# A change to a kernel

A Trainium2 kernel in raw Bass. Each change is traced through the code before it is run; then its result is given, and at the end why.

## The inputs

From the reference program:

~~~python
D_MODEL = 1024
BATCH = 1
SEQ = 1024
DEPTH = 1
MEM_LEN = 256
CONV_CH = D_MODEL // 4
CONV_K = 3
DIFF_HEADS = 4
DIFF_QK_DIM = D_MODEL // 16
DIFF_V_DIM = 2 * DIFF_QK_DIM
MEM_HEADS = 4
MEM_HEAD_DIM = D_MODEL // 16
DIFF_QK_TOTAL = DIFF_HEADS * 2 * DIFF_QK_DIM
DIFF_V_TOTAL = DIFF_HEADS * DIFF_V_DIM
MEM_TOTAL = MEM_HEADS * MEM_HEAD_DIM
IN_WIDTH = 3 * CONV_CH + 2 * DIFF_QK_TOTAL + DIFF_V_TOTAL + MEM_TOTAL
MIX_WIDTH = CONV_CH + DIFF_V_TOTAL + MEM_TOTAL
IN_SPLITS = (CONV_CH, 2 * CONV_CH, 3 * CONV_CH,
             3 * CONV_CH + DIFF_QK_TOTAL,
             3 * CONV_CH + 2 * DIFF_QK_TOTAL,
             3 * CONV_CH + 2 * DIFF_QK_TOTAL + DIFF_V_TOTAL)
N_BUCKETS = 32
MAX_DISTANCE = 128
Q_BLOCK = 128
N_EXPERTS = 32
TOP_K = 4
D_EXPERT = D_MODEL
SWIGLU_ALPHA = 1.702
SWIGLU_LIMIT = 7.0
EXPERT_BLOCK = 128
EPS = 1e-5
NEG = -1e30
kernel_name = "hymba_conv_diffattn_mem_moe_block"
_drawn_inputs = setup_inputs
def setup_inputs(seed: int = 0) -> dict:
    key = jax.random.key(seed)
    ks = jax.random.split(key, 20)
    f32 = jnp.float32
    L, D = DEPTH, D_MODEL
    nrm = lambda k, shape, s: jax.random.normal(k, shape, f32) * s
    gain = lambda k, shape: 1.0 + 0.01 * jax.random.normal(k, shape, f32)
    return {
        "x": jax.random.normal(ks[0], (BATCH, SEQ, D), f32),
        "mem": jax.random.normal(ks[1], (BATCH, MEM_LEN, D), f32),
        "rel_bias": nrm(ks[2], (N_BUCKETS, DIFF_HEADS), 0.5),
        "attn_norm_g": gain(ks[3], (L, D)),
        "w_mix_in": nrm(ks[4], (L, D, IN_WIDTH), D ** -0.5),
        "conv_w": nrm(ks[5], (L, CONV_K, CONV_CH), CONV_K ** -0.5),
        "lambda_qk": nrm(ks[6], (L, 4, DIFF_QK_DIM), 0.1),
        "diff_subln_g": gain(ks[7], (L, DIFF_V_DIM)),
        "mem_norm_g": gain(ks[8], (L, D)),
        "w_mem_kv": nrm(ks[9], (L, D, 2 * MEM_TOTAL), D ** -0.5),
        "w_mix_out": nrm(ks[10], (L, MIX_WIDTH, D), MIX_WIDTH ** -0.5),
        "ffn_norm_g": gain(ks[11], (L, D)),
        "router_w": nrm(ks[12], (L, D, N_EXPERTS), D ** -0.5),
        "router_b": nrm(ks[13], (L, N_EXPERTS), 0.01),
        "w_gate_up": nrm(ks[14], (L, N_EXPERTS, D, 2 * D_EXPERT), D ** -0.5),
        "b_gate_up": nrm(ks[15], (L, N_EXPERTS, 2 * D_EXPERT), 0.01),
        "w_down": nrm(ks[16], (L, N_EXPERTS, D_EXPERT, D), D_EXPERT ** -0.5),
        "b_down": nrm(ks[17], (L, N_EXPERTS, D), 0.01),
        "final_norm_g": gain(ks[18], (D,)),
    }
def setup_inputs(seed=0):
    import zlib
    import numpy as np
    out = dict(_drawn_inputs(seed))
    spreads = {}
    factors = {'diff_subln_g': 19.639,
     'mem_norm_g': 23.475,
     'b_gate_up': 34.859,
     'b_down': 118.953,
     'final_norm_g': 193.134,
     'ffn_norm_g': 5.739,
     'router_b': 19.197}
    for name, (base, spread) in spreads.items():
        noise = np.random.default_rng([zlib.crc32(name.encode()), seed]).standard_normal(out[name].shape)
        drawn = base * np.exp(spread * noise) if base else spread * noise
        out[name] = __import__('jax').numpy.asarray(drawn.astype(out[name].dtype))
    for name, factor in factors.items():
        out[name] = (out[name] * factor).astype(out[name].dtype)
    return out
~~~

## The kernel

This version passes the check below. Parts that the changes do not touch are left out, as marked.

~~~python
import math
from contextlib import ExitStack
import numpy as np
import concourse.bass as bass
from concourse import mybir
f32 = mybir.dt.float32
f32r = mybir.dt.float32r
bf16 = mybir.dt.bfloat16
i32 = mybir.dt.int32
u32 = mybir.dt.uint32
ALU = mybir.AluOpType
ACT = mybir.ActivationFunctionType
AX = mybir.AxisListType
P = 128
D = 1024
S = 1024
KD = D // P
NT = S // P
HALF = 512
MEM = 256
HEADS = 4
QK = 64
VD = 128
UW = 256
EXPERTS = 32
TOPK = 4
BUCKETS = 32
MAX_DISTANCE = 128
EPS = 1e-5
NEG = -1e30
LAM_INIT = 0.8 - 0.6 * math.exp(-0.3 * 0)
ALPHA = 1.702
LIMIT = 7.0
SCALE = QK ** -0.5
SLOTS = 12
PHASE1_SLOTS = 4
GU_UNITS = 8
DOWN_UNITS = 4
CAP = 384
BLOCKS = CAP // P
MAX_ITEMS = EXPERTS + S * TOPK // CAP
ENTRIES = MAX_ITEMS + 2
SIZES = [128, 144, 160, 176, 192, 224, 256, 288, 320, 352, 384]
LIST = EXPERTS * S
LIST_PAD = P
ROWS = S + P
LINE = S + P
def distance_one_hot():
    n = np.arange(S - 1, -1, -1, dtype=np.int32)
    exact = BUCKETS // 2
    nf = np.maximum(n, 1).astype(np.float32)
    large = exact + (np.log(nf / np.float32(exact)) / np.float32(math.log(MAX_DISTANCE / exact))
                     * np.float32(BUCKETS - exact)).astype(np.int32)
    bucket = np.where(n < exact, n, np.minimum(large, BUCKETS - 1))
    return (np.arange(BUCKETS)[:, None] == bucket[None, :]).astype(np.float32)
def hymba_kernel(nc, a, out):
    ctx = ExitStack()
    with ctx:
        def sb(name, shape, dt=f32):
            return ctx.enter_context(nc.sbuf_tensor(name, shape, dt))
        def sem(name):
            return ctx.enter_context(nc.semaphore(name))
        line_d = nc.dram_tensor("bias_line", (HEADS, LINE), f32, kind="Internal").ap()
        h_d = nc.dram_tensor("normed_rows", (ROWS, D), f32, kind="Internal").ap()
        acc_d = nc.dram_tensor("residual_rows", (ROWS, D), f32, kind="Internal").ap()
        list_d = nc.dram_tensor("expert_lists", (LIST + LIST_PAD, 2), f32, kind="Internal").ap()
        with ExitStack() as early_ctx:
            def early_sb(name, shape):
                return early_ctx.enter_context(nc.sbuf_tensor(name, shape, f32r))
            w_lo_r = early_sb("w_lo", [P, SLOTS, KD * UW])
            hT_hi = early_sb("hT_hi", [P, KD, S])
            hT_lo_r = early_sb("hT_lo", [P, KD, S])
            early_sb("mem_there", [P, 3072])
            w_hi_r = early_sb("w_hi", [P, 2, KD * UW])
        ring = sb("weight_ring", [P, SLOTS, KD * UW])
# ... lines 76 to 78 left out
        r_mem = sb("region_mem", [P, 3072])
        work = sb("work", [P, 6144])
        def slot(s):
            return ring[:, s, :].rearrange("p (k c) -> p k c", k=KD)
        def home(u):
            return (u + PHASE1_SLOTS) % SLOTS
        def arrived(u, it):
            before = 4 if home(u) < PHASE1_SLOTS else 0
            return it * 16 + 16 * (before + 1)
        def x_tile(t):
            return ring[:, 4 + t // 2, D * (t % 2):D * (t % 2) + D]
        def hT_lo(k):
            return hT_lo_r[:, k, :]
        def w_hi(u):
            return w_hi_r[:, u % 2, :]
        def w_lo(u):
            return w_lo_r[:, u % PHASE1_SLOTS, :]
# ... lines 96 to 100 left out
        memT = ring[:, 11, :].rearrange("p (k t) -> p k t", t=MEM)
        o_all = r_v[:, :].rearrange("p (i n) -> p i n", i=NT)
        v_rows = ring[:, 8:10, :].rearrange("p s n -> p (s n)").rearrange("p (t n) -> p t n", t=NT)
        master = r_bias[:, :].rearrange("p (h y) -> p h y", h=HEADS)
        qmT = r_mem[:, 0:2048].rearrange("p (c t) -> p c t", t=S)
        kmT = r_mem[:, 2048:2560].rearrange("p (c t) -> p c t", t=MEM)
        vm = r_mem[:, 2560:3072].rearrange("p (m n) -> p m n", m=2)
        wk = work[:, :].rearrange("p (s n) -> p s n", n=1024)
# ... lines 109 to 117 left out
        ident = sb("ident", [P, P])
# ... lines 119 to 122 left out
        attn_g, mem_g = (vecT[:, 8 * n:8 * n + 8] for n in range(2))
# ... lines 124 to 136 left out
        line = wk[0:HEADS, 5, :]
        line_neg = sb("line_neg", [HEADS, P])
# ... lines 139 to 142 left out
        ssq = sb("ssq", [P, 10])
# ... lines 144 to 149 left out
        d_neg = sb("d_neg", [P, 2, 2])
        d_sum = sb("d_sum", [P, 2, 2])
# ... lines 152 to 190 left out
        ps = ctx.enter_context(nc.psum_tensor("ps", [P, 8, 512], f32))
# ... lines 192 to 221 left out
        w_out = a["w_mix_out"][0].rearrange("(k p) n -> p k n", p=P)
        units = [w_in[:, :, UW * u:UW * u + UW] for u in range(10)]
        units += [w_kv[:, :, UW * u:UW * u + UW] for u in range(2)]
        units += [w_out[:, :, UW * u:UW * u + UW] for u in range(4)]
        groups = []
        for u in range(10):
            if u == 3:
                groups += [(-1, "line", n, 0) for n in range(2)]
            if u == 6:
                groups += [(-1, "bgu", 0, 0), (-1, "bdn", 0, 0)]
            if u in (7, 8):
                groups += [(u, "v", t, 0) for t in range(0, NT, 2)]
            else:
# ... lines 235 to 238 left out
        def group_dest(g):
            u, kind, x, half = groups[g]
            if kind == "v":
                return v_rows[:, x:x + 2, UW * (u - 7):UW * (u - 7) + UW]
            if kind == "line":
                return line[:, 512 * x:512 * x + 512]
            if kind == "rev":
                return master[:, x, HALF * half:HALF * half + HALF]
            if kind == "bgu":
                return bguT[:, :, :].rearrange("p e m -> p (e m)")
            if kind == "bdn":
                return bdnT[:, :, :].rearrange("p e m -> p (e m)")
            if kind == "km":
                return kmT
            if kind == "vm":
                return vm
            if u in wide:
                return wide[u][:, x, HALF * half:HALF * half + HALF]
            to, first = (qT, 3) if u < 5 else (kT, 5)
            return to[:, 2 * (u - first) + x, HALF * half:HALF * half + HALF]
        def group_source(g):
            bank = ps[:, g % 8, :]
            kind = groups[g][1]
            if kind in ("v", "km", "vm"):
                return bank.rearrange("p (a n) -> p a n", a=2)
            return {"line": bank[0:HEADS, :], "bdn": bank[:, 0:256]}.get(kind, bank)
        NG = len(groups)
        first_of = {kind: min(g for g in range(NG) if groups[g][1] == kind) for kind in ("line", "bgu", "rev")}
        last_of = [max(g for g in range(NG) if groups[g][0] == u) for u in range(12)]
        conv_ready = max(g for g in range(NG) if groups[g][0] in (0, 1, 2))
        def for_size(eng, kind, body, low=0, high=len(SIZES) + 1):
            if high - low == 1:
                body(SIZES[low] if low < len(SIZES) else 0)
                return
            mid = (low + high) // 2
            with eng.If(kind < mid + 1):
                for_size(eng, kind, body, low, mid)
            with eng.Else():
                for_size(eng, kind, body, mid, high)
        DOT_LINKS = 14
        CONV_LINKS = DOT_LINKS + 11
        block = ctx.enter_context(nc.Block())
        @block.sync
        def _(sp):
            x_v = a["x"][0]
            mem_v = a["mem"][0]
            def load_x(t):
                src = x_v[P * t:P * t + P, :] if t < NT else mem_v[P * (t - NT):P * (t - NT) + P, :]
                sp.dma_start(x_tile(t), src).then_inc(s_x[t], 16)
            def load_unit(n):
                if n >= PHASE1_SLOTS:
                    sp.wait_ge(s["proj_done"], last_of[n - PHASE1_SLOTS] + 1)
                sp.dma_start(slot(n % PHASE1_SLOTS), units[n]).then_inc(s_w[n % PHASE1_SLOTS], 16)
# ... lines 292 to 298 left out
                load_unit(n)
            sp.dma_start(lam_in, a["lambda_qk"][0].rearrange("a d -> (a d)").partition_broadcast(P)).then_inc(s["small_in"], 16)
            sp.dma_start(sub_g[:, :], a["diff_subln_g"][0].partition_broadcast(P)).then_inc(s["small_in"], 16)
            sp.dma_start(rel[:, :], a["rel_bias"]).then_inc(s["small_in"], 16)
            sp.dma_start(router_w[:, :, :], a["router_w"][0].rearrange("(k p) e -> p k e", p=P)).then_inc(s["small_in"], 16)
            sp.dma_start(router_b[:, :], a["router_b"][0].partition_broadcast(P)).then_inc(s["small_in"], 16)
            sp.wait_ge(s["x_turned"], 10)
            sp.dma_start(bgu_rows, a["b_gate_up"][0].rearrange("(g e) (m p) -> (e m) g p", g=4, p=P)).then_inc(s["mem_bias_in"], 16)
            sp.dma_start(bdn_rows, a["b_down"][0].rearrange("(g e) (m p) -> (e m) g p", g=2, p=P)).then_inc(s["mem_bias_in"], 16)
            sp.dma_start(one_hot, a["distance_one_hot"]).then_inc(s["mem_bias_in"], 16)
            for n in range(4, 6):
                load_unit(n)
            assert first_of["line"] % 2 == 0
            sp.wait_ge(s["proj_act"], first_of["line"] // 2 + 1)
            sp.wait_ge(s["proj_dve"], first_of["line"] // 2 + 1)
            sp.dma_start(line_d[:, 0:S], line).then_inc(s["line_out"], 16)
            sp.wait_ge(s["consts_made"], 1)
            sp.dma_start(line_d[:, S:LINE], line_neg[:, :]).then_inc(s["line_out"], 16)
            for n in range(6, 14):
                load_unit(n)
# ... lines 319 to 325 left out
            def unit_source(e, u):
                if u < GU_UNITS:
                    col = D * (u % 2) + UW * (u // 2)
                    w = w_gu
                else:
                    col = UW * (u - GU_UNITS)
                    w = w_dn
                return w[:, bass.ds(e, 1), :, col:col + UW].rearrange("p e k n -> p (e k) n")
            def load_first(u):
                sp.dma_start(slot(home(u)), unit_source(0, u)).then_inc(s_w[home(u)], 16)
# ... lines 336 to 390 left out
        def _(pool):
            pool.memset(ident[:, :], 0.0).then_inc(s["pool_chain"], 1)
            pool.wait_ge(s["pool_chain"], 1)
            pool.affine_select(out=ident[:, :], in_=ident[:, :], compare_op=ALU.not_equal, fill=1.0, base=0,
                               pattern=[[-1, P]], channel_multiplier=1).then_inc(s["ident_made"], 1)
            pool.memset(eps[:, :], EPS).then_inc(s["ident_made"], 1)
            pool.memset(blank[:, :, :], 0.0).then_inc(s["pool_chain"], 1)
            pool.memset(zeros, 0.0).then_inc(s["pool_chain"], 1)
            pool.wait_ge(s["pool_chain"], 3)
            pool.iota(blank.bitcast(i32)[:, :, 0], pattern=[[0, 2], [1, P]], base=S, channel_multiplier=0).then_inc(s["pool_chain"], 1)
            pool.wait_ge(s["pool_chain"], 4)
            pool.dma_start(list_d[0:LIST, :].rearrange("(p n) two -> p n two", p=P), blank).then_inc(s["lists_blank"], 16)
            pool.dma_start(list_d[LIST:LIST + LIST_PAD, :].rearrange("(a n) two -> a n two", a=1), blank[0:1, 0:P, :]).then_inc(s["lists_blank"], 16)
            z4 = zeros.unsqueeze(1).broadcast_to((P, 4, 256))
            pool.dma_start(h_d[S:ROWS, :].rearrange("p (a n) -> p a n", a=4), z4).then_inc(s["lists_blank"], 16)
            pool.dma_start(acc_d[S:ROWS, :].rearrange("p (a n) -> p a n", a=4), z4).then_inc(s["lists_blank"], 16)
            pool.memset(rev[:, :], 0.0).then_inc(s["pool_chain"], 1)
            pool.memset(ones_b[:, :], 1.0).then_inc(s["pool_chain"], 1)
            pool.memset(line_neg[:, :], NEG).then_inc(s["pool_chain"], 1)
            pool.iota(iota_ei[:, :], pattern=[[1, EXPERTS]], base=0, channel_multiplier=0).then_inc(s["pool_chain"], 1)
            pool.iota(iota_pi[:, :], pattern=[[0, 1]], base=-1, channel_multiplier=1).then_inc(s["pool_chain"], 1)
            pool.iota(pay.bitcast(i32)[:, :, :, 0], pattern=[[P, NT], [0, TOPK]], base=0, channel_multiplier=1).then_inc(s["pool_chain"], 1)
            pool.wait_ge(s["pool_chain"], 10)
            pool.affine_select(out=rev[:, :], in_=rev[:, :], compare_op=ALU.not_equal, fill=1.0, base=1 - P,
                               pattern=[[1, P]], channel_multiplier=1).then_inc(s["pool_chain"], 1)
            pool.affine_select(out=tri[:, :], in_=ones_b[:, :], compare_op=ALU.is_gt, fill=0.0, base=0,
                               pattern=[[1, P]], channel_multiplier=-1).then_inc(s["pool_chain"], 1)
            pool.tensor_copy(iota_e[:, :], iota_ei[:, :]).then_inc(s["pool_chain"], 1)
            pool.tensor_copy(iota_p[:, :], iota_pi[:, :]).then_inc(s["pool_chain"], 1)
            pool.wait_ge(s["pool_chain"], 14)
            pool.nop().then_inc(s["consts_made"], 1)
            for i in range(NT):
# ... lines 423 to 433 left out
            def load_list(first):
                pool.dma_start(idx_next[:, :, :], list_d[first, :].rearrange("(b p) two -> p b two", p=P))\
                    .then_inc(s["idx_in"], 16)
            def gather(entry):
                size = pool.value_load(table[2:3, entry], min_val=0, max_val=CAP + 1)
                for b in range(BLOCKS):
                    with pool.If(size > P * b + 1):
                        pool.indirect_dma_start(
                            xg[:, b, :], None, h_d[:, :],
                            bass.IndirectOffsetOnAxis(ap=idx_next.bitcast(i32)[:, b, 0:1], axis=0)).then_inc(s_gather[b], 16)
                    with pool.Else():
                        pool.dma_start(nothing[0:1, 2 * b, :], ident[0:1, 0:16]).then_inc(s_gather[b], 16)
# ... lines 446 to 455 left out
            with pool.Fori(0, MAX_ITEMS + 1) as it:
# ... lines 457 to 468 left out
                with pool.If(size_last > 0):
                    for b in range(BLOCKS):
# ... lines 471 to 479 left out
                        with pool.Else():
                            pool.dma_start(nothing[0:1, 2 * b + 1, :], ident[0:1, 0:16]).then_inc(s_scatter[b], 16)
                    for b in range(BLOCKS):
                        pool.wait_ge(s_scatter[b], it * 16 + 16)
# ... lines 484 to 486 left out
                with pool.If(size_now > 0):
                    pool.tensor_copy(idx_last[:, :, :], idx_now[:, :, :]).then_inc(s["pool_chain"], 1)
                    pool.wait_ge(s["pool_chain"], it + 15)
                    pool.sem_inc(s["pool_waited"], 1)
                    pool.tensor_copy(idx_now[:, :, :], idx_next[:, :, :]).then_inc(s["idx_moved"], 1)
        @block.tensor
        def _(pe):
            def mm(o, l, r, first, last):
                return pe.matmul(o, l, r, start=first, stop=last)
            pe.wait_ge(s["ident_made"], 1)
            pe.wait_ge(s["vecs_in"], 48)
            pe.transpose(ps[:, 0, 0:22], vecs[:, :], ident[0:22, 0:22]).then_inc(s["vecT_ps"], 1)
            for t in range(10):
                pe.wait_ge(s["x_normed"], t + 1)
                if t == 0:
                    pe.wait_ge(s["vecT_made"], 1)
                if t in (4, 8):
                    pe.wait_ge(s["h_act"], 2 * t)
                    pe.wait_ge(s["h_dve"], 2 * t)
                for k in range(KD):
                    last = pe.transpose(ps[:, k, P * (t % 4):P * (t % 4) + P], x_tile(t)[:, P * k:P * k + P], ident[:, :])
                last.then_inc(s["x_turned"], 1)
            for g in range(NG):
                u, kind, x, half = groups[g]
# ... lines 511 to 515 left out
                    pe.wait_ge(s["consts_made"], 1)
                if 0 <= u < 10:
                    pe.wait_ge(s["w_split"], u + 1)
                elif u >= 0:
                    pe.wait_ge(s_w[u % PHASE1_SLOTS], 16 * (u // PHASE1_SLOTS + 1))
                if g == 0:
                    pe.wait_ge(s["h_act"], 20)
                    pe.wait_ge(s["h_dve"], 20)
                if g >= 8:
                    pe.wait_ge(s["proj_act"] if g % 2 == 0 else s["proj_dve"], g // 2 - 3)
                w = slot(u % PHASE1_SLOTS)
                bank = ps[:, g % 8, :]
                pair = bank.rearrange("p (a n) -> p a n", a=2)
                if kind in ("t", "v"):
# ... lines 530 to 538 left out
                    for n in range(2):
                        toks = slice(P * (x + n), P * (x + n) + P)
                        for k in range(KD):
                            mm(pair[:, n, :], hT_hi[:, k, toks], whi[:, k, :], k == 0, False)
                            mm(pair[:, n, :], hT_hi[:, k, toks], wlo[:, k, :], False, False)
                            last = mm(pair[:, n, :], hT_lo(k)[:, toks], whi[:, k, :], False, k == KD - 1)
                elif kind == "line":
                    last = mm(bank[0:HEADS, :], rel[:, :], one_hot[:, 512 * x:512 * x + 512], True, True)
                elif kind == "rev":
                    last = mm(bank, rev[:, :], shifted[:, x, HALF * half:HALF * half + HALF], True, True)
                elif kind in ("bgu", "bdn"):
                    rows = bgu_rows if kind == "bgu" else bdn_rows
                    for n in range(rows.shape[1]):
# ... lines 552 to 560 left out
                last.then_inc(s["proj_done"], 1)
            pe.wait_ge(s["proj_act"], NG // 2)
            pe.wait_ge(s["proj_dve"], NG // 2)
            for i in range(NT + 2):
                if i < NT:
# ... lines 566 to 594 left out
            NU = NT * HEADS
# ... lines 596 to 631 left out
            def turn_heads(i):
                pe.wait_ge(s["e_y"], i + 1)
                if i >= 4:
                    pe.wait_ge(s["e_rank_read"], i - 3)
                if i >= 1:
                    pe.wait_ge(s["e_oT_act"], i)
                for h in range(HEADS):
                    last = pe.transpose(ps[:, 4, P * h:P * h + P], o_all[:, i, P * h:P * h + P], ident[:, :])
                last.then_inc(s["e_oT"], 1)
# ... lines 641 to 689 left out
            def turn_x(b, done):
                pe.wait_ge(s_gather[b], done * 16 + 16)
                if b > 0:
                    pe.wait_ge(s_xact[b - 1], done + 1)
                    pe.wait_ge(s_xdve[b - 1], done + 1)
                for half in range(2):
                    for k in range(4):
                        last = pe.transpose(ps[:, 4 + half, P * k:P * k + P],
                                            xg[:, b, HALF * half + P * k:HALF * half + P * k + P], ident[:, :])
                    last.then_inc(s_xps[b], 1)
            def turn_y(b, it):
                if b > 0:
                    pe.wait_ge(s_yact[b - 1], it + 1)
                    pe.wait_ge(s_ydve[b - 1], it + 1)
                for half in range(2):
                    for m in range(4):
                        last = pe.transpose(ps[:, 6 + half, P * m:P * m + P], yT[:, 4 * half + m, P * b:P * b + P], ident[:, :])
                    last.then_inc(s_yps[b], 1)
            def turn_rows(it, size_last, size_next):
                for b in range(BLOCKS):
                    if size_next is not None:
                        with pe.If(size_next > P * b + 1):
                            turn_x(b, it + 1)
                        with pe.Else():
                            pe.sem_inc(s_xps[b], 2)
                    with pe.If(size_last > P * b + 1):
                        turn_y(b, it)
                    with pe.Else():
                        pe.sem_inc(s_yps[b], 2)
# ... lines 719 to 756 left out
                def item(n):
                    if n > 0:
                        size_last, size_next = up_products(it, n)
                        turn_rows(it, size_last, size_next)
                        down_products(it, n)
                    else:
                        size_last = pe.value_load(table[2:3, bass.ds(it, 1)], min_val=0, max_val=CAP + 1)
                        pe.wait_ge(s["yT_act"], it * 4 + 2)
                        pe.wait_ge(s["yT_dve"], it * 4 + 2)
                        turn_rows(it, size_last, None)
                with pe.If(kind_now > 0):
                    for_size(pe, kind_now, item)
        @block.scalar
        def _(act):
            act.wait_ge(s["ident_made"], 2)
            for t in range(10):
                act.wait_ge(s_x[t], 16)
                act.activation(wk[:, 4, :], x_tile(t), ACT.Square, accum_out=ssq[:, t:t + 1]).then_inc(s["act_chain"], 1)
                act.wait_ge(s["act_chain"], t + 1)
                act.activation(std[:, t:t + 1], ssq[:, t:t + 1], ACT.Sqrt, scale=1.0 / D, bias=eps[:, :]).then_inc(s["x_std"], 1)
                if t in (3, 7, 9):
                    act.wait_ge(s["x_turned"], t + 1)
                    if t == 3:
                        act.wait_ge(s["vecT_made"], 1)
                    for k in range(0, KD, 2 if t == 9 else 1):
                        gain = (mem_g if t == 9 else attn_g)[:, k:k + 1]
                        to = memT[:, k, :] if t == 9 else hT_hi[:, k, HALF * (t // 4):HALF * (t // 4) + HALF]
                        act.activation(to, ps[:, k, 0:to.shape[1]], ACT.Identity, scale=gain).then_inc(s["h_act"], 1)
            def high_part(u):
                act.wait_ge(s_w[u % PHASE1_SLOTS], 16 * (u // PHASE1_SLOTS + 1))
                if u >= 2:
                    act.wait_ge(s["proj_done"], last_of[u - 2] + 1)
                act.activation(w_hi(u), slot(u % PHASE1_SLOTS).rearrange("p k c -> p (k c)"), ACT.Copy)\
                    .then_inc(s["w_high"], 1)
            high_part(0)
            high_part(1)
            for g in range(0, NG, 2):
                if g >= 2 and g - 1 in last_of[0:8]:
                    high_part(last_of.index(g - 1) + 2)
                act.wait_ge(s["proj_done"], g + 1)
                if groups[g][1] == "v":
                    act.wait_ge(s["dve_chain"], CONV_LINKS)
                if groups[g][1] == "line":
                    act.wait_ge(s["lists_blank"], 64)
                act.activation(group_dest(g), group_source(g), ACT.Copy).then_inc(s["proj_act"], 1)
            act.wait_ge(s["dve_chain"], DOT_LINKS)
            act.activation(lam[:, 2:4], lam[:, 0:2], ACT.Exp).then_inc(s["lam_exp"], 1)
            for i in range(NT + 1):
                if i < NT:
                    act.wait_ge(s["ms_done"], i + 1)
                    act.wait_ge(s["ms_max"], i + 1)
# ... lines 808 to 814 left out
                if i >= 1:
                    j = i - 1
                    act.wait_ge(s["ms_turned"], j + 1)
                    if j >= 2:
                        act.wait_ge(s["ms_av"], j - 1)
                    act.activation(wk[:, 2 + j % 2, 0:512], ps[:, 4, :], ACT.Copy).then_inc(s["ms_t_act"], 1)
            NU = NT * HEADS
            act.wait_ge(s["ms_turned"], NT)
            act.wait_ge(s["ms_av"], NT)
            def exponentials(j, c):
                kv = P * (j // HEADS + 1)
                act.wait_ge(s["ds_read"], 2 * j + c + 1)
                src = wk[:, 2 * (j % 2) + c, 0:kv]
                act.activation(src, src, ACT.Exp, bias=d_neg[:, j % 2, c:c + 1], accum_out=d_sum[:, j % 2, c:c + 1])\
                    .then_inc(s["ds_exp"], 1)
            for j in range(NU + 2):
                if j < NU:
                    exponentials(j, 0)
                if j >= 2:
                    n = j - 2
                    i, h = divmod(n, HEADS)
                    act.wait_ge(s["ds_av"], n + 1)
                    act.activation(o_all[:, i, VD * h:VD * h + VD], ps[:, 6 + n % 2, 0:VD], ACT.Copy,
                                   scale=d_inv[:, n % 3, 0:1]).then_inc(s["ds_out"], 1)
                    act.wait_ge(s["ds_out"], n + 1)
                    act.activation(sq_junk[:, :], o_all[:, i, VD * h:VD * h + VD], ACT.Square,
                                   accum_out=o_ssq[:, n:n + 1]).then_inc(s["ds_sq"], 1)
                if 1 <= j <= NU:
                    n = j - 1
# ... lines 844 to 853 left out
            def heads_turned(i):
                act.wait_ge(s["e_oT"], i + 1)
                act.activation(mixT[:, 2:6, P * i:P * i + P], ps[:, 4, :].rearrange("p (h t) -> p h t", h=HEADS), ACT.Copy)\
                    .then_inc(s["e_oT_act"], 1)
# ... lines 858 to 875 left out
            def read_x(b, done):
                act.wait_ge(s_xps[b], done * 2 + 1)
                act.activation(xT[:, 0:4, P * b:P * b + P], ps[:, 4, :].rearrange("p (k t) -> p k t", t=P), ACT.Copy)\
                    .then_inc(s_xact[b], 1)
            def read_y(b, it):
                act.wait_ge(s_yps[b], it * 2 + 1)
                act.wait_ge(s["idx_moved"], it + 1)
                act.wait_ge(s_scatter[b], it * 16)
                act.activation(y_rows[:, b, 0:512], ps[:, 6, :], ACT.Copy, scale=idx_last[:, b, 1:2]).then_inc(s_yact[b], 1)
            def read_rows(it, size_last, size_next):
                for b in range(BLOCKS):
                    if size_next is not None:
                        with act.If(size_next > P * b + 1):
                            read_x(b, it + 1)
                        with act.Else():
                            act.sem_inc(s_xact[b], 1)
                    with act.If(size_last > P * b + 1):
                        read_y(b, it)
                    with act.Else():
                        act.sem_inc(s_yact[b], 1)
            def gate_sigmoids(it, n):
                for j in range(KD):
                    act.wait_ge(s["gate_read"], it * 8 + 1 + (j + 1))
                    act.wait_ge(s["act_ready"], it * 8 + 1 + max(j - 1, 0))
                    act.activation(sig_b[:, j % 2, 0:n], gate_b[:, j % 2, 0:n], ACT.Sigmoid, scale=ALPHA).then_inc(s["sig_ready"], 1)
            def down_part(it, n):
                act.wait_ge(s["bias_now"], it * 2 + 2)
                for m in range(0, KD, 2):
                    act.wait_ge(s["down_ready"], it * 8 + (m + 1))
                    act.activation(yT[:, m, 0:n], ps[:, m % 4, 0:n], ACT.Identity, bias=b_now[:, 16 + m:17 + m]).then_inc(s["yT_act"], 1)
# ... lines 906 to 914 left out
                    def item(n):
                        if n > 0:
                            gate_sigmoids(it, n)
                            read_rows(it, size_last, size_next)
                            down_part(it, n)
                        else:
                            read_rows(it, size_last, None)
                    for_size(act, kind_now, item)
            for t in range(NT):
                act.wait_ge(s_final[t % 4], 16 * (t // 4 + 1))
                act.activation(wk[:, 4, :], wk[:, t % 4, :], ACT.Square, accum_out=e_ssq[:, t:t + 1]).then_inc(s["act_chain"], 1)
                act.wait_ge(s["act_chain"], 18 + t + 1)
                act.activation(e_std[:, t:t + 1], e_ssq[:, t:t + 1], ACT.Sqrt, scale=1.0 / D, bias=eps[:, :]).then_inc(s_fsq, 1)
        @block.vector
        def _(dve):
            chain = [0]
            def link(ins):
                chain[0] += 1
                ins.then_inc(s["dve_chain"], 1)
                dve.wait_ge(s["dve_chain"], chain[0])
            dve.wait_ge(s["vecT_ps"], 1)
            dve.tensor_copy(vecT[:, :], ps[:, 0, 0:22]).then_inc(s["vecT_made"], 1)
            dve.wait_ge(s["vecT_made"], 1)
            for t in range(10):
                dve.wait_ge(s["x_std"], t + 1)
                link(dve.reciprocal(rstd[:, t:t + 1], std[:, t:t + 1]))
                dve.tensor_scalar(x_tile(t), x_tile(t), rstd[:, t:t + 1], None, ALU.mult).then_inc(s["x_normed"], 1)
                if t in (3, 7, 9):
                    dve.wait_ge(s["x_turned"], t + 1)
                    if t == 9:
                        for k in range(1, KD, 2):
                            dve.tensor_scalar(memT[:, k, :], ps[:, k, 0:MEM], mem_g[:, k:k + 1], None, ALU.mult).then_inc(s["h_dve"], 1)
                    else:
                        cols = slice(HALF * (t // 4), HALF * (t // 4) + HALF)
                        for k in range(KD):
                            dve.wait_ge(s["h_act"], KD * (t // 4) + k + 1)
                            dve.scalar_tensor_tensor(out=hT_lo(k)[:, cols], in0=ps[:, k, :], scalar=attn_g[:, k:k + 1],
                                                     in1=hT_hi[:, k, cols].bitcast(f32), op0=ALU.mult, op1=ALU.subtract).then_inc(s["h_dve"], 1)
            dve.wait_ge(s["small_in"], 80)
            lv = lam_in.rearrange("p (a d) -> p a d", a=4)
            link(dve.tensor_tensor(lv[:, 0, :], lv[:, 0, :], lv[:, 1, :], ALU.mult))
            link(dve.tensor_tensor(lv[:, 2, :], lv[:, 2, :], lv[:, 3, :], ALU.mult))
            link(dve.reduce_sum(lam[:, 0:1], lv[:, 0, :], axis=AX.X))
            link(dve.reduce_sum(lam[:, 1:2], lv[:, 2, :], axis=AX.X))
            link(dve.tensor_scalar(sub_g[:, :], sub_g[:, :], 1.0 - LAM_INIT, None, ALU.mult))
            assert chain[0] == DOT_LINKS + 1
            def low_part(u):
                dve.wait_ge(s["w_high"], u + 1)
                whole = slot(u % PHASE1_SLOTS).rearrange("p k c -> p (k c)")
                dve.tensor_tensor(w_lo(u), whole, w_hi(u).bitcast(f32), ALU.subtract).then_inc(s["w_split"], 1)
            low_part(0)
            low_part(1)
            for g in range(1, NG, 2):
                if g >= 3 and g - 2 in last_of[0:8]:
                    low_part(last_of.index(g - 2) + 2)
                dve.wait_ge(s["proj_done"], g + 1)
                if groups[g][1] == "line":
                    dve.wait_ge(s["lists_blank"], 64)
                dve.tensor_copy(group_dest(g), group_source(g)).then_inc(s["proj_dve"], 1)
                if g == conv_ready + 2:
                    dve.wait_ge(s["proj_act"], 6)
                    dve.wait_ge(s["proj_dve"], 6)
                    for c in range(2):
                        link(dve.tensor_tensor(conv_u[:, c, :], conv_u[:, c, :], conv_c[:, c, :], ALU.mult))
                        link(dve.tensor_scalar(conv_c[:, c, :], conv_u[:, c, :], taps[:, 4 + c:5 + c], None, ALU.mult))
# ... lines 980 to 985 left out
                    assert chain[0] == CONV_LINKS
            dve.wait_ge(s["proj_act"], NG // 2)
            link(dve.tensor_scalar(bguT[:, :, 8:16], bguT[:, :, 8:16], 1.0, None, ALU.add))
            for i in range(NT + 2):
# ... lines 990 to 1013 left out
            NU = NT * HEADS
            dve.wait_ge(s["ms_av"], NT)
            def scores_read(j, c):
                i, h = divmod(j, HEADS)
                kv = P * (i + 1)
                dve.wait_ge(s["ds_done"], 2 * j + c + 1)
                if j >= 2:
                    dve.wait_ge(s["ds_turned"], j - 1)
                sc = wk[:, 2 * (j % 2) + c, 0:kv]
                raw = ps[:, 2 * c:2 * c + 2, :].rearrange("p b n -> p (b n)")[:, 0:kv]
                link(dve.scalar_tensor_tensor(out=sc, in0=raw, scalar=SCALE, in1=master[:, h, S - kv:S], op0=ALU.mult, op1=ALU.add))
                dve.tensor_reduce(d_neg[:, j % 2, c:c + 1], sc, axis=AX.X, op=ALU.max, negate=True).then_inc(s["ds_read"], 1)
            def difference(n):
                kv = P * (n // HEADS + 1)
                dve.wait_ge(s["ds_exp"], 2 * n + 2)
                if n >= 3:
                    dve.wait_ge(s["ds_out"], n - 2)
                link(dve.reciprocal(d_inv[:, n % 3, :], d_sum[:, n % 2, :]))
                link(dve.scalar_tensor_tensor(out=d_lam[:, n % 2:n % 2 + 1], in0=d_sum[:, n % 2, 0:1], scalar=lam[:, 5:6],
                                              in1=d_inv[:, n % 3, 1:2], op0=ALU.mult, op1=ALU.mult))
                p0, p1 = wk[:, 2 * (n % 2), 0:kv], wk[:, 2 * (n % 2) + 1, 0:kv]
                dve.scalar_tensor_tensor(out=p0, in0=p1, scalar=d_lam[:, n % 2:n % 2 + 1], in1=p0, op0=ALU.mult, op1=ALU.add)\
                    .then_inc(s["ds_diff"], 1)
# ... lines 1037 to 1045 left out
            def norm_heads(i):
                ov = o_all[:, i, :].rearrange("p (h n) -> p h n", h=HEADS)
                link(dve.tensor_tensor(ov, ov, o_rs[:, HEADS * i:HEADS * i + HEADS].unsqueeze(2).broadcast_to((P, HEADS, VD)), ALU.mult))
                dve.tensor_tensor(ov, ov, sub_g[:, :].unsqueeze(1).broadcast_to((P, HEADS, VD)), ALU.mult).then_inc(s["e_y"], 1)
            def ranks_read(j):
                dve.wait_ge(s["e_rank"], j + 1)
                dve.tensor_copy(place[:, :], ps[:, 4, 0:EXPERTS]).then_inc(s["e_rank_read"], 1)
                dve.wait_ge(s["e_rank_read"], j + 1)
# ... lines 1054 to 1144 left out
            def read_x(b, done):
                dve.wait_ge(s_xps[b], done * 2 + 2)
                dve.tensor_copy(xT[:, 4:8, P * b:P * b + P], ps[:, 5, :].rearrange("p (k t) -> p k t", t=P)).then_inc(s_xdve[b], 1)
            def read_y(b, it):
                dve.wait_ge(s_yps[b], it * 2 + 2)
                dve.wait_ge(s["idx_moved"], it + 1)
                dve.wait_ge(s_scatter[b], it * 16)
                dve.tensor_scalar(y_rows[:, b, 512:1024], ps[:, 7, :], idx_last[:, b, 1:2], None, ALU.mult).then_inc(s_ydve[b], 1)
            def read_rows(it, size_last, size_next):
                for b in range(BLOCKS):
                    if size_next is not None:
                        with dve.If(size_next > P * b + 1):
                            read_x(b, it + 1)
                        with dve.Else():
                            dve.sem_inc(s_xdve[b], 1)
                    with dve.If(size_last > P * b + 1):
                        read_y(b, it)
                    with dve.Else():
                        dve.sem_inc(s_ydve[b], 1)
# ... lines 1164 to 1183 left out
            def down_part(it, n):
                for m in range(1, KD, 2):
                    dve.wait_ge(s["down_ready"], it * 8 + (m + 1))
                    dve.tensor_scalar(yT[:, m, 0:n], ps[:, m % 4, 0:n], b_now[:, 16 + m:17 + m], None, ALU.add).then_inc(s["yT_dve"], 1)
# ... lines 1188 to 1202 left out
                    def item(n):
                        if n > 0:
                            activations(it, n)
                            read_rows(it, size_last, size_next)
                            down_part(it, n)
                        else:
                            read_rows(it, size_last, None)
# ... lines 1210 to 1216 left out
_INS = ["x", "mem", "rel_bias", "attn_norm_g", "w_mix_in", "conv_w", "lambda_qk", "diff_subln_g", "mem_norm_g",
        "w_mem_kv", "w_mix_out", "ffn_norm_g", "router_w", "router_b", "w_gate_up", "b_gate_up", "w_down", "b_down",
        "final_norm_g"]
def kernel(**inputs):
# ... lines 1221 to 1227 left out
    for key, value in arrays.items():
        aps[key[3:]] = nc.dram_tensor(key, value.shape, mybir.dt.from_np(value.dtype), kind="ExternalInput").ap()
    out = nc.dram_tensor("out_rows", (1, S, D), f32, kind="ExternalOutput").ap()
# ... lines 1231 to 1234 left out
~~~

## The check

Each version is built for the chip and then run in the instruction-level simulator with its race detector on. The run must end, and the outputs must be finite and agree with the reference within bounds. A version can fail by a data race, a semaphore race, a deadlock, NaN or inf, wrong values, a read of memory that it has not written, or a refusal by the build. The simulator fills memory that was never written with NaN and refuses most reads of bytes that still belong to an earlier tile.

## Change 1, to the kernel above

~~~diff
--- before.py
+++ after.py
@@ -86,7 +86,7 @@
             before = 4 if home(u) < PHASE1_SLOTS else 0
             return it * 16 + 16 * (before + 1)
         def x_tile(t):
-            return ring[:, 4 + t // 2, D * (t % 2):D * (t % 2) + D]
+            return ring[:, (4 + t // 2 if t < NT else 9), D * (t % 2):D * (t % 2) + D]
         def hT_lo(k):
             return hT_lo_r[:, k, :]
         def w_hi(u):
@@ -225,6 +225,8 @@
         units += [w_out[:, :, UW * u:UW * u + UW] for u in range(4)]
         groups = []
         for u in range(10):
+            if u == 1:
+                groups += [(-1, "mem", k, 0) for k in range(0, KD, 2)]
             if u == 3:
                 groups += [(-1, "line", n, 0) for n in range(2)]
             if u == 6:
@@ -244,6 +246,8 @@
                 return line[:, 512 * x:512 * x + 512]
             if kind == "rev":
                 return master[:, x, HALF * half:HALF * half + HALF]
+            if kind == "mem":
+                return memT[:, x:x + 2, :]
             if kind == "bgu":
                 return bguT[:, :, :].rearrange("p e m -> p (e m)")
             if kind == "bdn":
@@ -259,7 +263,7 @@
         def group_source(g):
             bank = ps[:, g % 8, :]
             kind = groups[g][1]
-            if kind in ("v", "km", "vm"):
+            if kind in ("v", "km", "vm", "mem"):
                 return bank.rearrange("p (a n) -> p a n", a=2)
             return {"line": bank[0:HEADS, :], "bdn": bank[:, 0:256]}.get(kind, bank)
         NG = len(groups)
@@ -302,7 +306,7 @@
             sp.dma_start(rel[:, :], a["rel_bias"]).then_inc(s["small_in"], 16)
             sp.dma_start(router_w[:, :, :], a["router_w"][0].rearrange("(k p) e -> p k e", p=P)).then_inc(s["small_in"], 16)
             sp.dma_start(router_b[:, :], a["router_b"][0].partition_broadcast(P)).then_inc(s["small_in"], 16)
-            sp.wait_ge(s["x_turned"], 10)
+            sp.wait_ge(s["x_turned"], NT)
             sp.dma_start(bgu_rows, a["b_gate_up"][0].rearrange("(g e) (m p) -> (e m) g p", g=4, p=P)).then_inc(s["mem_bias_in"], 16)
             sp.dma_start(bdn_rows, a["b_down"][0].rearrange("(g e) (m p) -> (e m) g p", g=2, p=P)).then_inc(s["mem_bias_in"], 16)
             sp.dma_start(one_hot, a["distance_one_hot"]).then_inc(s["mem_bias_in"], 16)
@@ -406,7 +410,7 @@
             pool.dma_start(acc_d[S:ROWS, :].rearrange("p (a n) -> p a n", a=4), z4).then_inc(s["lists_blank"], 16)
             pool.memset(rev[:, :], 0.0).then_inc(s["pool_chain"], 1)
             pool.memset(ones_b[:, :], 1.0).then_inc(s["pool_chain"], 1)
-            pool.memset(line_neg[:, :], NEG).then_inc(s["pool_chain"], 1)
+            pool.memset(line_neg[:, :], NEG / SCALE).then_inc(s["pool_chain"], 1)
             pool.iota(iota_ei[:, :], pattern=[[1, EXPERTS]], base=0, channel_multiplier=0).then_inc(s["pool_chain"], 1)
             pool.iota(iota_pi[:, :], pattern=[[0, 1]], base=-1, channel_multiplier=1).then_inc(s["pool_chain"], 1)
             pool.iota(pay.bitcast(i32)[:, :, :, 0], pattern=[[P, NT], [0, TOPK]], base=0, channel_multiplier=1).then_inc(s["pool_chain"], 1)
@@ -496,11 +500,11 @@
             pe.wait_ge(s["ident_made"], 1)
             pe.wait_ge(s["vecs_in"], 48)
             pe.transpose(ps[:, 0, 0:22], vecs[:, :], ident[0:22, 0:22]).then_inc(s["vecT_ps"], 1)
-            for t in range(10):
+            for t in range(NT):
                 pe.wait_ge(s["x_normed"], t + 1)
                 if t == 0:
                     pe.wait_ge(s["vecT_made"], 1)
-                if t in (4, 8):
+                if t == 4:
                     pe.wait_ge(s["h_act"], 2 * t)
                     pe.wait_ge(s["h_dve"], 2 * t)
                 for k in range(KD):
@@ -519,8 +523,8 @@
                 elif u >= 0:
                     pe.wait_ge(s_w[u % PHASE1_SLOTS], 16 * (u // PHASE1_SLOTS + 1))
                 if g == 0:
-                    pe.wait_ge(s["h_act"], 20)
-                    pe.wait_ge(s["h_dve"], 20)
+                    pe.wait_ge(s["h_act"], 16)
+                    pe.wait_ge(s["h_dve"], 16)
                 if g >= 8:
                     pe.wait_ge(s["proj_act"] if g % 2 == 0 else s["proj_dve"], g // 2 - 3)
                 w = slot(u % PHASE1_SLOTS)
@@ -542,6 +546,11 @@
                             mm(pair[:, n, :], hT_hi[:, k, toks], whi[:, k, :], k == 0, False)
                             mm(pair[:, n, :], hT_hi[:, k, toks], wlo[:, k, :], False, False)
                             last = mm(pair[:, n, :], hT_lo(k)[:, toks], whi[:, k, :], False, k == KD - 1)
+                elif kind == "mem":
+                    pe.wait_ge(s["x_normed"], 10)
+                    for n in range(2):
+                        for m in range(2):
+                            last = pe.transpose(pair[:, n, P * m:P * m + P], x_tile(NT + m)[:, P * (x + n):P * (x + n) + P], ident[:, :])
                 elif kind == "line":
                     last = mm(bank[0:HEADS, :], rel[:, :], one_hot[:, 512 * x:512 * x + 512], True, True)
                 elif kind == "rev":
@@ -771,17 +780,15 @@
             act.wait_ge(s["ident_made"], 2)
             for t in range(10):
                 act.wait_ge(s_x[t], 16)
-                act.activation(wk[:, 4, :], x_tile(t), ACT.Square, accum_out=ssq[:, t:t + 1]).then_inc(s["act_chain"], 1)
+                act.activation(r_mem[:, 2 * S:2 * S + D], x_tile(t), ACT.Square, accum_out=ssq[:, t:t + 1]).then_inc(s["act_chain"], 1)
                 act.wait_ge(s["act_chain"], t + 1)
                 act.activation(std[:, t:t + 1], ssq[:, t:t + 1], ACT.Sqrt, scale=1.0 / D, bias=eps[:, :]).then_inc(s["x_std"], 1)
-                if t in (3, 7, 9):
+                if t in (3, 7):
                     act.wait_ge(s["x_turned"], t + 1)
                     if t == 3:
                         act.wait_ge(s["vecT_made"], 1)
-                    for k in range(0, KD, 2 if t == 9 else 1):
-                        gain = (mem_g if t == 9 else attn_g)[:, k:k + 1]
-                        to = memT[:, k, :] if t == 9 else hT_hi[:, k, HALF * (t // 4):HALF * (t // 4) + HALF]
-                        act.activation(to, ps[:, k, 0:to.shape[1]], ACT.Identity, scale=gain).then_inc(s["h_act"], 1)
+                    for k in range(KD):
+                        act.activation(hT_hi[:, k, HALF * (t // 4):HALF * (t // 4) + HALF], ps[:, k, :], ACT.Identity, scale=attn_g[:, k:k + 1]).then_inc(s["h_act"], 1)
             def high_part(u):
                 act.wait_ge(s_w[u % PHASE1_SLOTS], 16 * (u // PHASE1_SLOTS + 1))
                 if u >= 2:
@@ -798,7 +805,14 @@
                     act.wait_ge(s["dve_chain"], CONV_LINKS)
                 if groups[g][1] == "line":
                     act.wait_ge(s["lists_blank"], 64)
-                act.activation(group_dest(g), group_source(g), ACT.Copy).then_inc(s["proj_act"], 1)
+                if groups[g][1] == "mem":
+                    k = groups[g][2]
+                    act.activation(memT[:, k, :], group_source(g)[:, 0, :], ACT.Identity, scale=mem_g[:, k:k + 1])
+                    act.activation(memT[:, k + 1, :], group_source(g)[:, 1, :], ACT.Identity, scale=mem_g[:, k + 1:k + 2])\
+                        .then_inc(s["proj_act"], 1)
+                    continue
+                act.activation(group_dest(g), group_source(g), ACT.Copy,
+                               scale=1.0 / SCALE if groups[g][1] == "line" else 1.0).then_inc(s["proj_act"], 1)
             act.wait_ge(s["dve_chain"], DOT_LINKS)
             act.activation(lam[:, 2:4], lam[:, 0:2], ACT.Exp).then_inc(s["lam_exp"], 1)
             for i in range(NT + 1):
@@ -825,7 +839,7 @@
                 kv = P * (j // HEADS + 1)
                 act.wait_ge(s["ds_read"], 2 * j + c + 1)
                 src = wk[:, 2 * (j % 2) + c, 0:kv]
-                act.activation(src, src, ACT.Exp, bias=d_neg[:, j % 2, c:c + 1], accum_out=d_sum[:, j % 2, c:c + 1])\
+                act.activation(src, src, ACT.Exp, scale=-1.0, bias=d_neg[:, j % 2, c:c + 1], accum_out=d_sum[:, j % 2, c:c + 1])\
                     .then_inc(s["ds_exp"], 1)
             for j in range(NU + 2):
                 if j < NU:
@@ -939,17 +953,13 @@
                 dve.wait_ge(s["x_std"], t + 1)
                 link(dve.reciprocal(rstd[:, t:t + 1], std[:, t:t + 1]))
                 dve.tensor_scalar(x_tile(t), x_tile(t), rstd[:, t:t + 1], None, ALU.mult).then_inc(s["x_normed"], 1)
-                if t in (3, 7, 9):
+                if t in (3, 7):
                     dve.wait_ge(s["x_turned"], t + 1)
-                    if t == 9:
-                        for k in range(1, KD, 2):
-                            dve.tensor_scalar(memT[:, k, :], ps[:, k, 0:MEM], mem_g[:, k:k + 1], None, ALU.mult).then_inc(s["h_dve"], 1)
-                    else:
-                        cols = slice(HALF * (t // 4), HALF * (t // 4) + HALF)
-                        for k in range(KD):
-                            dve.wait_ge(s["h_act"], KD * (t // 4) + k + 1)
-                            dve.scalar_tensor_tensor(out=hT_lo(k)[:, cols], in0=ps[:, k, :], scalar=attn_g[:, k:k + 1],
-                                                     in1=hT_hi[:, k, cols].bitcast(f32), op0=ALU.mult, op1=ALU.subtract).then_inc(s["h_dve"], 1)
+                    cols = slice(HALF * (t // 4), HALF * (t // 4) + HALF)
+                    for k in range(KD):
+                        dve.wait_ge(s["h_act"], KD * (t // 4) + k + 1)
+                        dve.scalar_tensor_tensor(out=hT_lo(k)[:, cols], in0=ps[:, k, :], scalar=attn_g[:, k:k + 1],
+                                                 in1=hT_hi[:, k, cols].bitcast(f32), op0=ALU.mult, op1=ALU.subtract).then_inc(s["h_dve"], 1)
             dve.wait_ge(s["small_in"], 80)
             lv = lam_in.rearrange("p (a d) -> p a d", a=4)
             link(dve.tensor_tensor(lv[:, 0, :], lv[:, 0, :], lv[:, 1, :], ALU.mult))
@@ -970,7 +980,14 @@
                 dve.wait_ge(s["proj_done"], g + 1)
                 if groups[g][1] == "line":
                     dve.wait_ge(s["lists_blank"], 64)
-                dve.tensor_copy(group_dest(g), group_source(g)).then_inc(s["proj_dve"], 1)
+                if groups[g][1] == "mem":
+                    k = groups[g][2]
+                    dve.tensor_tensor(group_dest(g), group_source(g), mem_g[:, k:k + 2].unsqueeze(2).broadcast_to((P, 2, MEM)), ALU.mult)\
+                        .then_inc(s["proj_dve"], 1)
+                elif groups[g][1] == "line":
+                    dve.tensor_scalar(group_dest(g), group_source(g), 1.0 / SCALE, None, ALU.mult).then_inc(s["proj_dve"], 1)
+                else:
+                    dve.tensor_copy(group_dest(g), group_source(g)).then_inc(s["proj_dve"], 1)
                 if g == conv_ready + 2:
                     dve.wait_ge(s["proj_act"], 6)
                     dve.wait_ge(s["proj_dve"], 6)
@@ -1021,8 +1038,8 @@
                     dve.wait_ge(s["ds_turned"], j - 1)
                 sc = wk[:, 2 * (j % 2) + c, 0:kv]
                 raw = ps[:, 2 * c:2 * c + 2, :].rearrange("p b n -> p (b n)")[:, 0:kv]
-                link(dve.scalar_tensor_tensor(out=sc, in0=raw, scalar=SCALE, in1=master[:, h, S - kv:S], op0=ALU.mult, op1=ALU.add))
-                dve.tensor_reduce(d_neg[:, j % 2, c:c + 1], sc, axis=AX.X, op=ALU.max, negate=True).then_inc(s["ds_read"], 1)
+                dve.tensor_tensor_reduce(sc, raw, master[:, h, S - kv:S], scale=-SCALE, scalar=3e38, op0=ALU.add, op1=ALU.min,
+                                         accum_out=d_neg[:, j % 2, c:c + 1]).then_inc(s["ds_read"], 1)
             def difference(n):
                 kv = P * (n // HEADS + 1)
                 dve.wait_ge(s["ds_exp"], 2 * n + 2)
~~~

### Trace

1. The hunks, in order.
 - `x_tile`: mem tiles 8 and 9 move from ring slot 8 to slot 9.
 - Four `"mem"` groups (k = 0, 2, 4, 6) enter before unit 1. Their destination is `memT[:, x:x + 2, :]` and their source is a bank split in two.
 - SP waits `x_turned` 8 instead of 10. Pool fills `line_neg` with `NEG / SCALE`.
 - PE's turn loop shrinks to 8 trips, its `h_act`/`h_dve` waits drop to 16, and a transpose branch appears.
 - ACT's Square output moves to `r_mem[:, 2048:3072]`, its t == 9 evacuation goes, mem and line evacuations change, and Exp gets `scale=-1.0`.
 - DVE loses its t == 9 evacuation, gains mem and line branches, and uses one `tensor_tensor_reduce` for scores.

2. Group numbers. The passing code waits for 6 + 6 evacuations of units 0 to 2, which fits 12 groups, four per unit. Now unit 0 is g 0..3, mem is 4..7, unit 1 is 8..11, unit 2 is 12..15 and line is 16..17. `first_of["line"]` = 16 is even, so the assert holds. SP then waits for 9 on both counters, which covers g 16 and g 17. Adding four groups keeps NG's parity, so the `NG // 2` waits still name the whole set.

3. Do the mem groups get their inputs? PE waits `x_normed` 10, after which both slot-9 tiles are normalised. For x = 0, `pair[:, 0, 0:128]` and `[128:256]` take chunk 0 of tiles 8 and 9, and `pair[:, 1, :]` takes chunk 1. The last group takes chunks 6 and 7. These are fp32 transposes into banks 4 to 7. Those banks were emptied before `h_act` 16 and `h_dve` 16 at g = 0. Group 8 reuses bank 0 under `proj_act` >= 1, and group 12 reuses bank 4 under `proj_act` >= 3, which is group 4's evacuation.

4. Evacuation of mem. ACT handles g 4 and 6 (k = 0, 4) and DVE handles g 5 and 7 (k = 2, 6). ACT's first activation has no increment, but ScalarE's queue is strict FIFO and the second carries `proj_act`. The two write different columns. DVE's operands are all [P, 2, 256], with one PSUM input and one broadcast SBUF input, which is legal. `memT` readers, km and vm, come many groups later behind bank-reuse waits on these counters.

5. The weight split and `continue`. At g = 4, `g - 1` = 3 = `last_of[0]`, so `high_part(2)` runs before the mem branch. At g = 5, `low_part(2)` runs. Unit 1 ends at 11, giving `high_part(3)` at g = 12 and `low_part(3)` at g = 13. Unit 2 ends at 15, giving `high_part(4)` at 16 and `low_part(4)` at 17. PE reaches g = 8 needing `w_split` >= 2, which comes from `low_part(1)`. No cycle appears.

6. Slot 9 and `r_mem`. `v_rows` covers slots 8 and 9, and its groups are evacuated after PE's mem transposes through `proj_done`. The Square junk occupies the `kmT`/`vm` columns. Each Square is waited through `act_chain`, long before km. Where the bias rows, `one_hot`, `lam_in` and `zeros` lie is left out, so an overlap cannot be tested.

7. Does the mask survive? Line values are multiplied by 8 and `line_neg` becomes -8e30, which is finite in fp32. The score is `(raw + master) * -SCALE`, which gives the negated old score, with masked entries +1e30. The min gives the negated max, and `Exp(-sc + d_neg)` equals exp(score - max). The 3e38 start exceeds every entry. The removed `link` ordered the old write against the old reduction, and a single instruction now does both. ACT's printed waits on `dve_chain` use only `DOT_LINKS` and `CONV_LINKS`, both reached earlier.

8. Does the convolution still wait for its inputs? The trigger is `g == conv_ready + 2`. `conv_ready` was 11 and is now 15, so the trigger moves from 13 to 17. The lines under it are unchanged: `dve.wait_ge(s["proj_act"], 6)` and `dve.wait_ge(s["proj_dve"], 6)`. Before, six on each side meant g 0, 2, .., 10 and g 1, 3, .., 11, all of units 0 to 2. Now six ACT evacuations end at g 10 and six DVE evacuations end at g 11. Units 0 to 2 need 8 and 8. Groups 12 to 15, all of unit 2, are outside both waits.

9. Is unit 2 covered some other way? On the ACT side, `low_part(4)` waits `w_high` >= 5, and that comes from `high_part(4)`, issued after ACT's group 14. Given ScalarE's strict FIFO this plausibly covers 12 and 14. On the DVE side, the copies of g 13 and 15 raise `proj_dve` to 7 and 8. PE at g = 17 asks only `proj_dve` >= 5, `high_part(4)` asks `proj_done` >= 16, which is PE work, and `low_part(4)` waits on nothing that DVE's group 15 produced. No printed wait before the first convolution instruction covers 13 or 15.

10. Does DVE program order suffice? The Trainium skill's Vector engine page says the DRAIN does not make a same-engine read-after-write safe, and that a semaphore or an intervening DVE op removes the stale read. Here `low_part(4)` and the line evacuation intervene, so silicon would likely read right values. The race detector asks for an ordering, however, and this kernel waits after every dependent DVE pair through `link` or an explicit count, the old `proj_dve` 6 among them.

11. Is unit 2 read at once? The first op is `conv_u * conv_c`. The `wide` mapping is left out. If unit 2 is one of these two, the first product may meet the uncovered copy. If it is the third factor, `link` waits come first and would cover the copy. The names suit an order b, c, u, with u from unit 2, but that is not shown.

12. Weighing. Waits, counts and arithmetic elsewhere close. The one stale pair is the two 6s at the convolution, which leave unit 2's evacuations, certainly DVE's 13 and 15, without a semaphore before the convolution. The forecast is a data race there on `conv_u` or `conv_c`, weakened by the hidden mapping and by DVE's own order.

Verdict before the run: it fails with a data race (chance of passing: 36 in 100).

### Result

The version passed the check.

## Why change 1 passed

A near version failed with a data race:

~~~text
RaceCondition: Single-core race (core 0)
WRITE(work) without proper synchronization with prior op WRITE(work) that updates mem_bias_in to 16, but this WRITE only waited on mem_bias_in >= 0. The prior op is SDMA packets on HWDGE queue of SP (qSPDynamicHW) engines 0,1,2,3,4,5,6,7,8,9,10,11,12,13,14,15 (#22 on engine 0).
Prior Instruction I-75 :  SP DMACopy wait:S[x_turned]>=8 out=[dt.float32@work_set+4096:[[6144, 128], [128, 4], [1, 128]]] in=[dt.float32@in_b_gate_up_set:[[128, 128], [16384, 4], [1, 128]]] queue=qSPDynamicHW mode=Copy oob_is_err=True cce_op=AluOpType.bypass single_packet=False ant_dge_precooked=True  update:S[mem_bias_in]+=16
[cut]
~~~

From that version to this one:

~~~diff
--- before.py
+++ after.py
@@ -781,5 +781,5 @@
             for t in range(10):
                 act.wait_ge(s_x[t], 16)
-                act.activation(wk[:, 4, :], x_tile(t), ACT.Square, accum_out=ssq[:, t:t + 1]).then_inc(s["act_chain"], 1)
+                act.activation(r_mem[:, 2 * S:2 * S + D], x_tile(t), ACT.Square, accum_out=ssq[:, t:t + 1]).then_inc(s["act_chain"], 1)
                 act.wait_ge(s["act_chain"], t + 1)
                 act.activation(std[:, t:t + 1], ssq[:, t:t + 1], ACT.Sqrt, scale=1.0 / D, bias=eps[:, :]).then_inc(s["x_std"], 1)
~~~

The riskiest edit is `sp.wait_ge(s["x_turned"], NT)`. It lets the `bgu_rows` DMA start after eight turned tiles, while ACT may still be squaring mem tiles 8 and 9.

In the near version those Squares wrote their unused output to `wk[:, 4, :]`, which is `work` elements 4096 to 5119. The message's I-75 waits only for `x_turned` >= 8 and writes `work` from offset 4096, four runs of 128, so 4096 to 4607. The later write waited for `mem_bias_in` >= 0, meaning it did not wait for the DMA. That write is cut from the message, but the Square's output is the only thing that differs in the version that passed, so it is the Square of t = 8 or 9.

The old wait for 10 covered every Square: each turn needs `x_normed`, which needs `x_std`, which follows `act_chain`. `x_turned` 8 covers only tiles 0 to 7.

The line that keeps this version right writes `r_mem[:, 2 * S:2 * S + D]`, elements 2048 to 3071. These hold `kmT` and `vm`, written much later. `early_sb("mem_there", [P, 3072])` appears to keep the early weight buffers off that region. The deciding rule, from the message, is that an engine's write over bytes that an earlier SP DMA writes needs a wait that covers that DMA.

On a chip. No chip run of this version is shown, and a pass in the simulator leaves that open.

The trace in hindsight. Steps 8 to 11 led to the wrong forecast. The count in step 8 stands: the waits remain at 6 while units 0 to 2 now need 8 on each side. Step 10 then held that "The race detector asks for an ordering" for DVE's own copies; the Vector engine page says that one intervening DVE op removes the stale read, but that is about silicon, not about the race detector. Here `low_part(4)` and the group 17 evacuation stand between. Step 11 could not show that unit 2 is read before a `link`. The pass shows no report on this pair, and the stale count remains in the passing version.

Step 6 said that an overlap with the bias rows "cannot be tested". It did not ask why Square left `wk[:, 4, :]` in the same change that lowered `x_turned` from 10 to `NT`. Those two printed hunks point at the real hazard: nothing orders Squares 8 and 9 against DMAs released at eight.

To carry over. When a DMA's wait count is lowered, list every access that the old count covered and the new one does not, including unused outputs such as the Square that only feeds `accum_out`, and check that none touches the DMA's destination.
